# A change to a kernel

A Trainium2 kernel in raw Bass. Each change is traced through the code before it is run; then its result is given, and at the end why.

## The inputs

From the reference program:

~~~python
D_MODEL = 2048
BATCH = 1
SEQ = 256
DEPTH = 1
CHUNK = 64
EPS = 1e-6
RET_HEADS = 8
RET_QK_DIM = D_MODEL // 16
RET_V_DIM = D_MODEL // 8
RET_QK_WIDTH = RET_HEADS * RET_QK_DIM
RET_V_WIDTH = RET_HEADS * RET_V_DIM
ROPE_BASE = 10000.0
ATT_HEAD_DIM = 64
ATT_Q_HEADS = D_MODEL // ATT_HEAD_DIM
ATT_KV_HEADS = ATT_Q_HEADS // 8
ATT_Q_WIDTH = ATT_Q_HEADS * ATT_HEAD_DIM
ATT_KV_WIDTH = ATT_KV_HEADS * ATT_HEAD_DIM
ATT_WINDOW = 128
WIN_CHUNKS = ATT_WINDOW // CHUNK
SPLITS = (RET_QK_WIDTH, RET_QK_WIDTH, RET_V_WIDTH, RET_V_WIDTH, ATT_Q_WIDTH, ATT_KV_WIDTH, ATT_KV_WIDTH)
IN_WIDTH = sum(SPLITS)
N_BRANCHES = 2
D_FF = 4 * D_MODEL
kernel_name = "hybrid_retention_swa_sink_gated_block"
_drawn_inputs = setup_inputs
def setup_inputs(seed: int = 0) -> dict:
    key = jax.random.key(seed)
    ks = jax.random.split(key, 14)
    f32 = jnp.float32
    def w(k, shape, fan_in):
        return jax.random.normal(k, shape, f32) * (fan_in ** -0.5)
    def gain(k, shape):
        return 1.0 + 0.02 * jax.random.normal(k, shape, f32)
    return {
        "x": jax.random.normal(ks[0], (BATCH, SEQ, D_MODEL), f32),
        "norm_mix_g": gain(ks[1], (DEPTH, D_MODEL)),
        "w_in": w(ks[2], (DEPTH, D_MODEL, IN_WIDTH), D_MODEL),
        "ret_norm_g": gain(ks[3], (DEPTH, RET_V_WIDTH)),
        "attn_sinks": 0.5 * jax.random.normal(ks[4], (DEPTH, ATT_Q_HEADS), f32),
        "w_ret_branch": w(ks[5], (DEPTH, RET_V_WIDTH, D_MODEL), RET_V_WIDTH),
        "w_attn_branch": w(ks[6], (DEPTH, ATT_Q_WIDTH, D_MODEL), ATT_Q_WIDTH),
        "w_gate": w(ks[7], (DEPTH, D_MODEL, N_BRANCHES * D_MODEL), D_MODEL),
        "w_out": w(ks[8], (DEPTH, D_MODEL, D_MODEL), D_MODEL),
        "norm_ffn_g": gain(ks[9], (DEPTH, D_MODEL)),
        "w_up": w(ks[10], (DEPTH, D_MODEL, D_FF), D_MODEL),
        "w_down": w(ks[11], (DEPTH, D_FF, D_MODEL), D_FF),
        "norm_final_g": gain(ks[12], (D_MODEL,)),
    }
def setup_inputs(seed=0):
    import zlib
    import numpy as np
    out = dict(_drawn_inputs(seed))
    spreads = {}
    factors = {'norm_mix_g': 3.837,
     'ret_norm_g': 22.49,
     'attn_sinks': 195.07,
     'norm_ffn_g': 11.478,
     'norm_final_g': 24.535}
    for name, (base, spread) in spreads.items():
        noise = np.random.default_rng([zlib.crc32(name.encode()), seed]).standard_normal(out[name].shape)
        drawn = base * np.exp(spread * noise) if base else spread * noise
        out[name] = __import__('jax').numpy.asarray(drawn.astype(out[name].dtype))
    for name, factor in factors.items():
        out[name] = (out[name] * factor).astype(out[name].dtype)
    return out
~~~

## The kernel

This version passes the check below. Parts that the changes do not touch are left out, as marked.

~~~python
import concourse.bass as bass
from concourse import mybir
from contextlib import ExitStack
import numpy as np
P = 128
D = 2048
S = 256
TILES = S // P
COLS = 512
KCH = D // P
UNITS = 8
UCH = KCH // UNITS
SQ = 32
LOADS = 4
GROUPS = D // COLS
GCH = COLS // P
EPS = 1e-6
CHUNK = 64
NCHUNK = S // CHUNK
RET_HEADS = 8
RET_QK = D // 16
RET_V = D // 8
ATT_D = 64
KV_HEADS = 4
RET_COLS = S + (S - P)
ATT_SCALE = ATT_D ** -0.5
# ... lines 27 to 31 left out
SMALL = P + 2 * TILES * (RET_QK // 2) + 4 * KCH
KEYS = [(0, CHUNK, 0), (0, 2 * CHUNK, 0), (CHUNK, 2 * CHUNK, 1), (2 * CHUNK, 2 * CHUNK, 2)]
class Block:
    def __init__(self, first, step=0, j=0):
        self.number = j * step + first
        self.parity = first % 2
        self.turn = j * (step // 2) + first // 2
# ... lines 39 to 42 left out
    def part(self, u):
# ... lines 44 to 46 left out
class Steps:
    def __init__(self, sem):
        self.sem, self.base, self.here, self.total = sem, 0, 0, 0
    def step(self, instruction):
        instruction.then_inc(self.sem, 1)
        self.here += 1
        self.total += 1
    def wait(self, engine):
        engine.wait_ge(self.sem, self.base + self.here)
    def enter_loop(self, j, first, per):
        self.before, self.base, self.here = self.total, j * per + (self.total - first * per), 0
# ... lines 58 to 65 left out
def build(nc, x, x_t, w_in, w_ret, w_att, w_gate, w_out, w_up, w_down, g_fin,
          small_c, decay_c, out):
    f32, f32r = mybir.dt.float32, mybir.dt.float32r
    ALU, ACT, AX = mybir.AluOpType, mybir.ActivationFunctionType, mybir.AxisListType
    ds = bass.ds
    ctx = ExitStack()
    with ctx:
        here = [(nc.sbuf_base + 63) // 64 * 64]
        def place(name, shape, dt, at=None):
            size = int(np.prod(shape[1:])) * 4
            if at is None:
                at = here[0]
                here[0] += (size + 31) // 32 * 32
            return nc.alloc_sbuf_tensor_at(name, shape, dt, offset=at)
        def sem(name):
            return ctx.enter_context(nc.semaphore(name))
        K = 1024
        at_a = here[0]
        ta_hi = place("ta_hi", [P, KCH, S], f32r)
        ta_lo = place("ta_lo", [P, KCH, S], f32r)
        at_b = here[0]
        tb_hi = place("tb_hi", [P, KCH, S], f32r)
        tb_lo = place("tb_lo", [P, KCH, S], f32r)
        at_c = here[0]
        tc_hi = place("tc_hi", [P, KCH, S], f32r)
        tc_lo = place("tc_lo", [P, KCH, S], f32r)
        at_m = here[0]
        mix = place("mix", [P, TILES, D], f32)
# ... lines 94 to 96 left out
        buf = [place(f"buf{i}", [P, TILES, COLS], f32) for i in range(4)]
        gfin = place("gfin", [P, D], f32)
        kst = place("kst", [P, 2, S], f32)
# ... lines 100 to 102 left out
        ident = small[:, 0:P]
        rope = small[:, P:P + 2 * TILES * half_qk].rearrange("p (a t d) -> p a t d", a=2, t=TILES)
        gmix, gret, gffn, sink = [small[:, SMALL - (4 - i) * KCH:SMALL - (3 - i) * KCH] for i in range(4)]
        roper = place("roper", [P, 2, TILES, half_qk], f32)
        nsink = place("nsink", [P, 16], f32)
# ... lines 108 to 111 left out
        ssq2 = place("ssq2", [P, TILES, GROUPS], f32)
# ... lines 113 to 115 left out
        ssqr = place("ssqr", [P, 2, TILES], f32)
        powr = place("powr", [P, 2, TILES], f32)
        retsc = place("retsc", [P, 2, TILES], f32)
        mhalf = place("mhalf", [P, 4], f32)
        mx = place("mx", [P, 4], f32)
        negm = place("negm", [P, 4], f32)
        esd = place("esd", [P, 4], f32)
        es = place("es", [P, 4], f32)
        sums = place("sums", [P, 4], f32)
        den = place("den", [P, 4], f32)
        rden = place("rden", [P, 4], f32)
        assert here[0] <= nc.sbuf_usable_end, here[0]
        xin = place("xin", [P, TILES, D], f32, at_b)
# ... lines 129 to 135 stand in the diff
        kT = place("kT", [P, KV_HEADS, S], f32, at_m)
        vwin = place("vwin", [P, 3, KV_HEADS, P], f32, at_m + 4 * K)
        prob = place("prob", [P, 4, P], f32, at_m + 10 * K)
        probT = place("probT", [P, 4, P], f32, at_m + 12 * K)
        acc = [ctx.enter_context(nc.psum_tensor(f"acc{i}", [P, TILES, COLS], f32)) for i in range(2)]
        tps = ctx.enter_context(nc.psum_tensor("tps", [P, GCH, S], f32))
        sps = ctx.enter_context(nc.psum_tensor("sps", [P, 4, P], f32))
# ... lines 143 to 148 stand in the diff
        evacuated = [sem("evacuated0"), sem("evacuated1")]
        xt_full = [sem(f"xt_full{u}") for u in range(UNITS)]
        first_full, x_full = sem("first_full"), sem("x_full")
        xt_gained, xt_hi = sem("xt_gained"), sem("xt_hi")
        warm = sem("warm")
        const_full, fin_full = sem("const_full"), sem("fin_full")
        decay_full = sem("decay_full")
# ... lines 156 to 161 stand in the diff
        hT_ready, retT_ready, h2T_ready = sem("hT_ready"), sem("retT_ready"), sem("h2T_ready")
# ... lines 163 to 169 stand in the diff
        kst_ready, rs_full, ptr_ready = sem("kst_ready"), sem("rs_full"), sem("ptr_ready")
        rssq_ready, rms_ready, rpow_ready, ret_ready = sem("rssq_ready"), sem("rms_ready"), sem("rpow_ready"), sem("ret_ready")
        rgate_ready, gated_ready = sem("rgate_ready"), sem("gated_ready")
        m_ready, u_ready = sem("m_ready"), sem("u_ready")
        x1_sq, ms2_ready, rstd2_ready = sem("x1_sq"), sem("ms2_ready"), sem("rstd2_ready")
        down_sq, ms3_ready, rstd3_ready = sem("down_sq"), sem("ms3_ready"), sem("rstd3_ready")
        tile_done, added, last_sq = sem("tile_done"), sem("added"), sem("last_sq")
        final_g, final_act, final_dve, stored = sem("final_g"), sem("final_act"), sem("final_dve"), sem("stored")
        T_K, T_Q = 0, 1
# ... lines 179 to 183 left out
        spare = [a[:].rearrange("p (k n) s -> p k (n s)", n=COLS // S) for a in (ta_hi, ta_lo)]
        def last_slot(part, u):
            ring = (whi, wlo)[part]
            return ring[:, u * UCH:(u + 1) * UCH, :] if u < UNITS // 2 else spare[part][:, u * UCH - KCH // 2:(u + 1) * UCH - KCH // 2, :]
        turned = buf[1][:].rearrange("p t (m n) -> p (t m) n", n=S)
        def gained(u):
            place = buf[2][:, 1, :] if u == 0 else buf[2 + u % 2][:, 0, :]
            return place.rearrange("p (k n) -> p k n", n=S)
        block = ctx.enter_context(nc.Block())
        @block.sync
        def _(sp):
            def load(B, src, s):
# ... lines 196 to 199 left out
                sp.dma_start(raw[:, GCH * s:GCH * (s + 1), :],
                             src).then_inc(raw_full[s], 16)
            def load_block(B, w, col, row=0):
                for s in range(LOADS):
                    load(B, w[ds(row + s * 512, 512), ds(col, COLS)], s)
            def load_xt(u):
                ch = slice(u * UCH, (u + 1) * UCH)
# ... lines 207 to 211 left out
            sp.dma_start(raw[:, UCH:GCH, :], w[:, UCH:GCH, :]).then_inc(raw_full[0], 16)
# ... lines 213 to 240 left out
            sp.wait_ge(s_full, 16)
# ... lines 242 to 265 left out
            for t in range(TILES):
                for h in range(2):
                    cols = slice(ACT_COLS + h * DVE_COLS, ACT_COLS + (h + 1) * DVE_COLS)
                    sp.wait_ge(final_dve, 2 * t + h + 1)
                    sp.dma_start(out[t * P:(t + 1) * P, cols], final[:, t, cols]).then_inc(stored, 16)
            sp.wait_ge(stored, 3 * TILES * 16)
        @block.tensor
        def _(pe):
            def gemm(B, hi, lo, u0, u1):
                for u in range(u0, u1):
                    if u == 0 and B.reused:
                        pe.wait_ge(evacuated[B.parity], B.turn)
                    pe.wait_ge(lo_ready, B.part(u))
                    for kk in range(UCH):
                        k, slot = u * UCH + kk, (u * UCH + kk) % (KCH // 2)
                        for t in range(TILES):
                            tok = slice(t * P, (t + 1) * P)
                            for n, (a, b) in enumerate(((hi, whi), (hi, wlo), (lo, whi))):
                                last = nc.tensor.matmul(acc[B.parity][:, t, :], a[:, k, tok], b[:, slot, :],
                                                        start=(k == 0 and n == 0), stop=(k == KCH - 1 and n == 2))
                    last.then_inc(unit_done, 1)
            def scores(g, c):
# ... lines 288 to 300 stand in the diff
                pe.wait_ge(p_ready, n + 1)
                if later(n):
                    pe.wait_ge(att_lo, n)
# ... lines 304 to 309 stand in the diff
                pe.wait_ge(pt_ready, g * NCHUNK + c + 1)
                nc.tensor.matmul(pps[:].rearrange(flat), vst[:, KEYS[c][2], :], probT[:].rearrange(flat),
                                 start=True, stop=True).then_inc(av_full, 1)
            pe.wait_ge(warm, 1)
            for _ in range(WARM_UP):
                nc.tensor.matmul(pps[:, 0, :], mix[:, 0, 0:P], mix[:, 0, 0:P], start=True, stop=True)
            pe.wait_ge(first_full, 16)
            pe.wait_ge(xt_gained, 1)
            for k in range(UCH):
                for t in range(TILES):
                    last = nc.tensor.matmul(acc[0][:, t, :], gained(0)[:, k, t * P:(t + 1) * P], raw[:, k, :],
                                            start=(k == 0), stop=False)
            last.then_inc(unit_done, 1)
# ... lines 323 to 326 left out
            def tail_a(g, B, hi, lo):
                gemm(B, hi, lo, 0, 1)
                attend(g, 0)
                gemm(B, hi, lo, 1, 4)
                prob_transposes(g, 1)
                scores(g, 2)
# ... lines 333 to 345 stand in the diff
                A, R = Block(B1, 2, j), Block(B1 + 1, 2, j)
                if first:
                    gemm(A, ta_hi, ta_lo, 0, 8)
                    pe.wait_ge(const_full, 16)
                else:
                    tail_a(j - 1, A, ta_hi, ta_lo)
# ... lines 352 to 366 left out
            gemm(Block(B2 + 1), tb_hi, tb_lo, 0, 3)
            prob_transposes(3, 3)
            gemm(Block(B2 + 1), tb_hi, tb_lo, 3, 4)
            attend(3, 3)
            gemm(Block(B2 + 1), tb_hi, tb_lo, 4, 6)
            pe.wait_ge(att_lo, 16)
            gemm(Block(B2 + 1), tb_hi, tb_lo, 6, 8)
            with pe.Fori(1, 4) as j:
                gemm(Block(B2, 2, j), ta_hi, ta_lo, 0, 8)
                gemm(Block(B2 + 1, 2, j), tb_hi, tb_lo, 0, 8)
            def stage3(j, first):
# ... lines 378 to 383 left out
                for i in range(2):
                    q = qkT[:, ds(j * 2 + i, 1), :].rearrange("p a n -> p (a n)")
                    nc.tensor.matmul(rs_ps[i][:, 0:S], kst[:, i, 0:P], q, start=True, stop=True)
                    nc.tensor.matmul(rs_ps[i][:, S:RET_COLS], kst[:, i, P:S],
                                     qkT[:, ds(j * 2 + i, 1), P:S].rearrange("p a n -> p (a n)"),
                                     start=True, stop=True).then_inc(rs_full, 1)
                gemm(G, ta_hi, ta_lo, 2, 5)
                pe.wait_ge(evacuated[1], V.turn + 1)
# ... lines 392 to 394 left out
                for i in range(2):
                    v = [buf[0][:, t, i * RET_V:(i + 1) * RET_V] for t in range(TILES)]
                    nc.tensor.matmul(out_ps[:, i, 0, :], ptr[:, i, 0:P], v[0], start=True, stop=True)
                    nc.tensor.matmul(out_ps[:, i, 1, :], ptr[:, i, P:S], v[0], start=True, stop=False)
                    last = nc.tensor.matmul(out_ps[:, i, 1, :], ptr[:, i, S:RET_COLS], v[1], start=False, stop=True)
                last.then_inc(ret_full, 1)
# ... lines 401 to 404 left out
            def stage4(j, first):
                gemm(Block(B4, 2, j), ta_hi, ta_lo, 0, 8)
                if first:
                    pe.wait_ge(retT_ready, 3)
                    gemm(Block(B4 + 1), tb_hi, tb_lo, 0, 6)
                    pe.wait_ge(retT_ready, 4)
                    gemm(Block(B4 + 1), tb_hi, tb_lo, 6, 8)
                else:
                    gemm(Block(B4 + 1, 2, j), tb_hi, tb_lo, 0, 8)
# ... lines 414 to 423 left out
            def stage6(q, first, last=False):
# ... lines 425 to 432 left out
                for i in range(1, 5):
                    hi, lo = (ta_hi, ta_lo) if i < 4 else (tb_hi, tb_lo)
# ... lines 435 to 440 left out
                for i in range(5, 8):
                    if i == 7 and last:
                        gemm_by_tile(Block(LAST))
                    else:
                        gemm(B[i], tb_hi, tb_lo, 0, 8)
            def gemm_by_tile(B):
                pe.wait_ge(evacuated[B.parity], B.turn)
                for t in range(TILES):
                    tok = slice(t * P, (t + 1) * P)
                    for u in range(UNITS):
                        if t == 0:
                            pe.wait_ge(lo_ready, B.part(u))
                        for kk in range(UCH):
                            k = u * UCH + kk
                            whi_k, wlo_k = [last_slot(part, u)[:, kk, :] for part in range(2)]
                            for n, (a, b) in enumerate(((tb_hi, whi_k), (tb_hi, wlo_k), (tb_lo, whi_k))):
# ... lines 457 to 464 left out
        def _(act):
            def split(B, u0, u1):
                for u in range(u0, u1):
# ... lines 468 to 472 left out
                    nc.scalar.activation(whi[:, s:s + UCH, :], raw[:, u * UCH:(u + 1) * UCH, :],
                                         ACT.Copy).then_inc(hi_ready, 1)
            def scaled(B, dst, func, scale):
                act.wait_ge(unit_done, B.unit(UNITS - 1))
                for t in range(TILES):
                    last = nc.scalar.activation(dst[:, t, :], acc[B.parity][:, t, :], func, scale=scale[:, t:t + 1])
                return last
            def hi_from_turned(turn, dst, g):
                act.wait_ge(t_full, turn + 1)
                nc.scalar.activation(dst[:, ds(g * GCH, GCH), :], turned, ACT.Copy).then_inc(t_hi, 1)
            def hi_from_gained(turn, src, dst, g):
                act.wait_ge(t_free, turn + 1)
                nc.scalar.activation(dst[:, ds(g * GCH, GCH), :], src[:].rearrange("p t (k n) -> p (t k) n", n=S),
                                     ACT.Copy).then_inc(t_hi, 1)
            def exps(g, c):
                n = g * NCHUNK + c
                kn = KEYS[c][1]
                act.wait_ge(negm_ready, n + 1)
# ... lines 491 to 497 stand in the diff
                n = g * NCHUNK + c
                act.wait_ge(pt_full, n + 1)
                if c:
                    act.wait_ge(av_full, n)
# ... lines 502 to 512 stand in the diff
            def hi_of_x(u):
                act.wait_ge(xt_gained, u + 1)
                nc.scalar.activation(ta_hi[:, u * UCH:(u + 1) * UCH, :], gained(u), ACT.Copy).then_inc(xt_hi, 1)
            for u in range(1, UNITS):
                if u % 2 == 0:
                    split(B, u, u + 1)
# ... lines 519 to 541 left out
            def stage1(j, first):
                A, R = Block(B1, 2, j), Block(B1 + 1, 2, j)
                if first:
                    split(A, 0, 4)
                    act.wait_ge(x_full, 16)
                    for t in range(TILES):
# ... lines 548 to 555 left out
                    kv = [acc[0][:, t, :].rearrange("p (s g d) -> p s g d", s=2, d=ATT_D) for t in range(TILES)]
                    twice = [(t, e) for t in range(TILES) for e in range(2)]
                    for t, e in twice:
                        last = nc.scalar.activation(kd[:, t, :, e, :], kv[t][:, 0], ACT.Copy, scale=rstd[:, t:t + 1])
                    last.then_inc(keys_ready, 1)
                    for t, e in twice:
                        last = nc.scalar.activation(vd[:, 2 * t, :, e, :], kv[t][:, 1], ACT.Copy, scale=rstd[:, t:t + 1])
                    last.then_inc(evacuated[0], 1)
                    split(A, 6, 8)
                    split(R, 0, 4)
                else:
                    tail_a(j - 1, A)
                    tail_r(j - 1, R)
                    act.wait_ge(turned_1, j + T_Q)
                scaled(A, buf[0], ACT.Copy, rstd).then_inc(evacuated[1], 1)
                split(R, 4, 7)
                if not first:
                    probs_out(j - 1, 3)
                split(R, 7, 8)
                if not first:
                    attended_hi(j - 1, 3)
            stage1(0, True)
            with act.Fori(1, 4) as j:
# ... lines 579 to 585 stand in the diff
            split(Block(B2 + 1), 7, 8)
            attended_hi(3, 3)
            with act.Fori(1, 4) as j:
                G, A = Block(B2, 2, j), Block(B2 + 1, 2, j)
                split(G, 0, 8)
                split(A, 0, 4)
                act.wait_ge(evacuated[0], A.turn)
                scaled(G, buf[2], ACT.Tanh, rstd_half).then_inc(evacuated[1], 1)
                split(A, 4, 8)
            def retention_squares(j, B):
                act.wait_ge(ret_full, j + 1)
                for i in range(2):
                    for t in range(TILES):
                        last = nc.scalar.activation(junk3[:, i, t, :], out_ps[:, i, t, :], ACT.Square,
                                                    accum_out=ssqr[:, i, t:t + 1])
                last.then_inc(rssq_ready, 1)
            junk3 = buf[3][:].rearrange("p t (i e) -> p i t e", i=2)
            def tail3(j, B):
                split(B, 0, 1)
                retention_squares(j, B)
                split(B, 1, 4)
                scaled(Block(B3 + 1, 2, j), buf[2], ACT.Tanh, rstd_half).then_inc(rgate_ready, 1)
                split(B, 4, 8)
            def stage3(j, first):
# ... lines 610 to 616 stand in the diff
                nc.scalar.activation(kst[:], qkT[:, ds(j * 2 + RET_HEADS, 2), :], ACT.Copy).then_inc(kst_ready, 1)
                split(G, 0, 2)
                if not first:
                    hi_from_gained(j + (T_STAGE3 - 1), buf[2], tb_hi, j - 1)
                split(G, 2, 4)
                if not first:
                    act.wait_ge(ret_full, j)
                scaled(V, buf[0], ACT.Copy, rstd).then_inc(evacuated[1], 1)
# ... lines 625 to 628 left out
            def stage4(j, first):
# ... lines 630 to 636 left out
                if first:
                    hi_from_gained(T_STAGE3 + 3, buf[2], tb_hi, 3)
# ... lines 639 to 641 left out
                else:
                    act.wait_ge(evacuated[0], R.turn)
# ... lines 644 to 648 left out
            def residual_squares(B, j, done):
                act.wait_ge(evacuated[B.parity], B.turn + 1)
                for t in range(TILES):
                    last = nc.scalar.activation(buf[3][:, t, :], mix[:, t, j * COLS:(j + 1) * COLS], ACT.Square,
                                                accum_out=ssq2[:, t, j:j + 1])
                last.then_inc(done, 1)
# ... lines 655 to 667 left out
            def stage6(q, first, last=False):
# ... lines 669 to 673 left out
                for i in range(1, 5):
# ... lines 675 to 681 left out
                    hi_from_turned(q * 4 + (T_STAGE6 + i - 1), tb_hi, i - 1)
                for i in range(5, 8):
                    if i == 7 and last:
# ... lines 685 to 688 left out
                    if i < 7 or not last:
                        split(B[i], 5, 8)
            def split_last(B):
                for u in range(UNITS):
# ... lines 693 to 696 left out
                    nc.scalar.activation(last_slot(0, u), raw[:, u * UCH:(u + 1) * UCH, :], ACT.Copy).then_inc(hi_ready, 1)
# ... lines 698 to 704 left out
            for t in range(TILES):
# ... lines 706 to 710 left out
                nc.scalar.activation(final[:, t, 0:ACT_COLS], final[:, t, 0:ACT_COLS], ACT.Copy,
                                     scale=rstd3[:, t:t + 1]).then_inc(final_act, 1)
# ... lines 713 to 715 left out
        def _(dve):
            V_ = nc.vector
            mine = Steps(own)
            def split(B, u0, u1):
                for u in range(u0, u1):
                    dve.wait_ge(hi_ready, B.part(u))
                    s = u * UCH % (KCH // 2)
                    V_.tensor_tensor(wlo[:, s:s + UCH, :], raw[:, u * UCH:(u + 1) * UCH, :],
                                     whi[:, s:s + UCH, :].bitcast(f32), ALU.subtract).then_inc(lo_ready, 1)
            pieces = [(i, o) for i in range(0, P, SQ) for o in range(0, P, SQ)]
            def turn(src, dst, n0, n1, done=None):
                for i, o in pieces[n0:n1]:
                    last = V_.transpose(dst(i, o), src[i:i + SQ, :, :, o:o + SQ])
                if done:
                    last.then_inc(done, 1)
            def by_chunk(src):
                return src.rearrange("p t (m f) -> p m t f", f=P)
# ... lines 733 to 741 stand in the diff
                for u in range(u0, u1):
                    at = [16 * (u - u0 + i) // (u1 - u0) for i in range(2)]
                    turn(by_chunk(src), to_tokens(turned), at[0], at[1], t_full if u == u1 - 1 else None)
                    split(B, u, u + 1)
            def gain(turn, dst, gains, g):
                dve.wait_ge(t_full, turn + 1)
                gsl = gains[:, ds(g * GCH, GCH)].unsqueeze(2).to_broadcast([P, GCH, S])
                V_.tensor_tensor(dst[:].rearrange("p t (k n) -> p (t k) n", n=S), turned, gsl, ALU.mult).then_inc(t_free, 1)
            def lo_from_gained(n, src, hi, lo, g, done):
                dve.wait_ge(t_hi, n)
                V_.tensor_tensor(lo[:, ds(g * GCH, GCH), :], src[:].rearrange("p t (k n) -> p (t k) n", n=S),
                                 hi[:, ds(g * GCH, GCH), :].bitcast(f32), ALU.subtract).then_inc(done, 1)
            def lo_from_turned(n, hi, lo, g):
                dve.wait_ge(t_hi, n)
# ... lines 756 to 762 stand in the diff
                ch = slice(u * UCH, (u + 1) * UCH)
                dve.wait_ge(xt_full[u], 16)
                if u >= 3:
                    dve.wait_ge(hT_ready, u - 2)
                V_.tensor_tensor(gained(u), xt[:, ch, :], gmix[:, ch].unsqueeze(2).to_broadcast([P, UCH, S]),
                                 ALU.mult).then_inc(xt_gained, 1)
            def lo_of_x(u, n):
                ch = slice(u * UCH, (u + 1) * UCH)
                dve.wait_ge(xt_hi, n)
                V_.tensor_tensor(ta_lo[:, ch, :], gained(u), ta_hi[:, ch, :].bitcast(f32), ALU.subtract).then_inc(hT_ready, 1)
            gain_xt(0)
            gain_xt(1)
            for u in range(1, UNITS):
                if u % 2 == 0:
                    split(B, u, u + 1)
                if 1 < u < UNITS - 1:
                    gain_xt(u + 1)
                lo_of_x(u, u)
                if u % 2:
                    split(B, u, u + 1)
# ... lines 783 to 795 stand in the diff
                V_.tensor_tensor(esd[:], negm[:], nsink[:, ds(g * 4, 4)], ALU.subtract).then_inc(negm_ready, 1)
            def normalise(g, c):
                n = g * NCHUNK + c
                kn = KEYS[c][1]
                dve.wait_ge(exp_done, n + 1)
                mine.step(V_.tensor_tensor(den[:], sums[:], es[:], ALU.add))
                mine.wait(dve)
                mine.step(V_.reciprocal(rden[:], den[:]))
                if c == 0:
                    mine.step(V_.memset(prob[:, :, kn:P], 0.0))
                mine.wait(dve)
                V_.tensor_tensor(prob[:, :, 0:kn], prob[:, :, 0:kn], rden[:].unsqueeze(2).to_broadcast([P, 4, kn]),
# ... lines 808 to 818 stand in the diff
                half = RET_QK // 2
                v = acc[B.parity][:].rearrange("p t (h x d) -> p t h x d", x=2, d=half)
                cos = roper[:, 0].unsqueeze(2).to_broadcast([P, TILES, 4, half])
                sin = roper[:, 1].unsqueeze(2).to_broadcast([P, TILES, 4, half])
                o = buf[1][:].rearrange("p t (h x d) -> p t h x d", x=2, d=half)
                tmp = [b[:].rearrange("p t (h d) -> p t h d", d=half)[:, :, 4 * i:4 * i + 4, :]
                       for b in (buf[2], buf[3]) for i in range(2)]
                V_.tensor_tensor(tmp[0], v[:, :, :, 0, :], cos, ALU.mult)
                V_.tensor_tensor(tmp[1], v[:, :, :, 1, :], sin, ALU.mult)
                mine.step(V_.tensor_tensor(tmp[2], v[:, :, :, 1, :], cos, ALU.mult))
                V_.tensor_tensor(tmp[3], v[:, :, :, 0, :], sin, ALU.mult).then_inc(evacuated[B.parity], 1)
                dve.wait_ge(turned_1, g + T_Q)
# ... lines 831 to 836 stand in the diff
                split(B, 2, 4)
                maxima(g, 1)
                rotate(g, R)
                split(B, 4, 6)
                normalise(g, 1)
# ... lines 842 to 853 stand in the diff
                normalise(g, 3)
                attended_lo(g, 2)
            def stage1(j, first):
                A, R = Block(B1, 2, j), Block(B1 + 1, 2, j)
                if first:
                    split(A, 0, 5)
                    dve.wait_ge(ssq_ready, 2)
                    V_.tensor_scalar(msq[:, 0:2], ssq[:], 1.0 / D, EPS, ALU.mult, ALU.add).then_inc(ms_ready, 1)
                    dve.wait_ge(pow_ready, 1)
                    V_.tensor_scalar(rstd_half[:], rstd[:], 0.5, None, ALU.mult).then_inc(rstd_ready, 1)
                    split(A, 5, 6)
                    mine.step(V_.tensor_tensor(roper[:], rope,
                                               rstd[:].unsqueeze(1).unsqueeze(3).to_broadcast([P, 2, TILES, RET_QK // 2]), ALU.mult))
                    dve.wait_ge(keys_ready, 1)
                    turn(by_chunk(buf[1][:]), to_tokens(kT[:]), 0, 4)
# ... lines 869 to 872 left out
                    turn(by_chunk(buf[1][:]), to_tokens(kT[:]), 4, 8)
                    split(A, 7, 8)
                    turn(by_chunk(buf[1][:]), to_tokens(kT[:]), 8, 12)
                    split(R, 0, 1)
                    turn(by_chunk(buf[1][:]), to_tokens(kT[:]), 12, 16, turned_1)
                    split(R, 1, 4)
                else:
# ... lines 880 to 889 stand in the diff
                    attended_lo(j - 1, 3)
                maxima(j, 0)
            stage1(0, True)
            mine_at = OWN_STAGE1
            with dve.Fori(1, 4) as j:
                mine.enter_loop(j, 1, mine_at)
                stage1(j, False)
            mine.leave_loop(3, mine_at)
            def gate(B):
                dve.wait_ge(evacuated[1], B.turn + 1)
                mine.step(V_.tensor_scalar(buf[2][:], buf[2][:], 0.5, 0.5, ALU.mult, ALU.add))
            def gated_attention(j):
                B = Block(B2 + 1, 2, j)
                dve.wait_ge(unit_done, B.unit(UNITS - 1))
                mine.wait(dve)
                V_.tensor_tensor(mix[:, :, ds(j * COLS, COLS)], buf[2][:], acc[0][:], ALU.mult).then_inc(evacuated[0], 1)
# ... lines 906 to 911 left out
            with dve.Fori(1, 4) as j:
                mine.enter_loop(j, 1, OWN_STAGE2)
# ... lines 914 to 919 left out
            mine.leave_loop(3, OWN_STAGE2)
            def tail3(j, B):
                split(B, 0, 2)
                dve.wait_ge(rssq_ready, j + 1)
                V_.tensor_scalar(msq[:], ssqr[:].rearrange("p i t -> p (i t)"), 1.0 / RET_V, EPS, ALU.mult, ALU.add).then_inc(rms_ready, 1)
                split(B, 2, 3)
                dve.wait_ge(rpow_ready, j + 1)
                mine.step(V_.tensor_tensor(retsc[:], powr[:], rstd_half[:].unsqueeze(1).to_broadcast([P, 2, TILES]), ALU.mult))
                mine.wait(dve)
                V_.tensor_tensor(buf[1][:].rearrange("p t (i e) -> p i t e", i=2), out_ps,
                                 retsc[:].unsqueeze(3).to_broadcast([P, 2, TILES, RET_V]), ALU.mult).then_inc(ret_read, 1)
# ... lines 931 to 933 left out
                V_.tensor_tensor(buf[3][:], buf[1][:], acc[0][:], ALU.mult).then_inc(evacuated[0], 1)
                dve.wait_ge(evacuated[0], Block(B3 + 1, 2, j).turn + 1)
                V_.scalar_tensor_tensor(buf[3][:].rearrange(flat), buf[2][:].rearrange(flat), 1.0,
                                        buf[3][:].rearrange(flat), ALU.add, ALU.mult).then_inc(gated_ready, 1)
                split(B, 4, 5)
                dve.wait_ge(gated_ready, j + 1)
                for u in range(5, 8):
                    turn(by_chunk(buf[3][:]), to_tokens(turned), 4 * (u - 5), 4 * (u - 4))
                    split(B, u, u + 1)
            def after3(j, B):
                turn(by_chunk(buf[3][:]), to_tokens(turned), 12, 16, t_full)
# ... lines 945 to 947 left out
                lo_from_gained(j + 1, buf[2], tb_hi, tb_lo, j, retT_ready)
            def decayed(j):
                for i in range(2):
                    dve.wait_ge(rs_full, j * 2 + (i + 1))
                    V_.tensor_tensor(ptr[:, i, :], rs_ps[i][:, 0:RET_COLS], decay[:, ds(j * 2 + i, 1), :].rearrange("p a n -> p (a n)"),
                                     ALU.mult).then_inc(ptr_ready, 1)
# ... lines 954 to 968 left out
            with dve.Fori(1, 4) as j:
                mine.enter_loop(j, 1, OWN_STAGE3)
                stage3(j, False)
            mine.leave_loop(3, OWN_STAGE3)
            def merge(j):
                B = Block(B4 + 1, 2, j)
                dve.wait_ge(unit_done, B.unit(UNITS - 1))
                mine.wait(dve)
                dve.wait_ge(t_full, j + T_STAGE4)
                V_.tensor_tensor(buf[3][:], buf[2][:], acc[0][:], ALU.mult).then_inc(evacuated[0], 1)
                dve.wait_ge(evacuated[0], B.turn + 1)
                V_.tensor_tensor(buf[3][:], buf[3][:], mix[:, :, ds(j * COLS, COLS)], ALU.add).then_inc(m_ready, 1)
# ... lines 981 to 995 left out
            with dve.Fori(1, 4) as j:
                mine.enter_loop(j, 1, OWN_STAGE4)
                stage4(j, False)
            mine.leave_loop(3, OWN_STAGE4)
# ... lines 1000 to 1003 left out
            def inverse_rms(done):
                mine.step(V_.tensor_reduce(sum2[:], ssq2[:], AX.X, ALU.add))
                mine.wait(dve)
                V_.tensor_scalar(msq[:, 0:2], sum2[:], 1.0 / D, EPS, ALU.mult, ALU.add).then_inc(done, 1)
            for j in range(GROUPS + 1):
# ... lines 1009 to 1019 left out
                else:
                    prev = Block(B5 + j - 1)
                    split_and_turn(B, 4, 6, T_STAGE5 + j - 1, mix[:, :, (j - 1) * COLS:j * COLS],
                                   evacuated[prev.parity], prev.turn + 1)
# ... lines 1024 to 1030 left out
            def square(B):
                dve.wait_ge(evacuated[B.parity], B.turn + 1)
                V_.tensor_tensor(buf[0][:], buf[0][:], buf[0][:], ALU.mult).then_inc(u_ready, 1)
            def stage6(q, first, last=False):
# ... lines 1035 to 1039 left out
                for i in range(1, 5):
# ... lines 1041 to 1043 left out
                    lo_from_turned(q * 4 + (12 + i), tb_hi, tb_lo, i - 1)
                for i in range(5, 8):
                    if i == 7 and last:
# ... lines 1047 to 1052 left out
                    if i < 7 or not last:
                        split(B[i], 4, 8)
            def split_last(B):
                for u in range(UNITS):
                    dve.wait_ge(hi_ready, B.part(u))
                    V_.tensor_tensor(last_slot(1, u), raw[:, u * UCH:(u + 1) * UCH, :],
                                     last_slot(0, u).bitcast(f32), ALU.subtract).then_inc(lo_ready, 1)
# ... lines 1060 to 1064 left out
            for B in (Block(LAST - 3), Block(LAST - 2), Block(LAST - 1)):
                dve.wait_ge(evacuated[B.parity], B.turn + 1)
            early = (GROUPS - 1) * COLS
            V_.tensor_tensor(final[:, :, 0:early], mix[:, :, 0:early],
                             gfin[:, 0:early].unsqueeze(1).to_broadcast([P, TILES, early]), ALU.mult).then_inc(final_g, 1)
            dve.wait_ge(down_sq, 15)
            for t in range(TILES):
# ... lines 1072 to 1075 left out
                V_.tensor_tensor(final[:, t, early:D], sl, gfin[:, early:D], ALU.mult).then_inc(final_g, 1)
                dve.wait_ge(last_sq, t + 1)
                mine.step(V_.tensor_reduce(sum2[:, t:t + 1], ssq2[:, t, :], AX.X, ALU.add))
                mine.wait(dve)
                V_.tensor_scalar(msq[:, t:t + 1], sum2[:, t:t + 1], 1.0 / D, EPS, ALU.mult, ALU.add).then_inc(ms3_ready, 1)
                dve.wait_ge(rstd3_ready, t + 1)
                dve.wait_ge(final_g, t + 2)
                for h in range(2):
                    cols = slice(ACT_COLS + h * DVE_COLS, ACT_COLS + (h + 1) * DVE_COLS)
                    V_.tensor_scalar(final[:, t, cols], final[:, t, cols], rstd3[:, t:t + 1], None, ALU.mult).then_inc(final_dve, 1)
        @block.gpsimd
        def _(pool):
            nc.gpsimd.memset(mhalf[:], -0.5).then_inc(mhalf_set, 1)
            pool.wait_ge(mhalf_set, 1)
# ... lines 1090 to 1096 stand in the diff
            for j in range(4):
                pool.wait_ge(rms_ready, j + 1)
                nc.gpsimd.tensor_tensor(powr[:].rearrange("p i t -> p (i t)"), msq[:], mhalf[:], ALU.pow).then_inc(rpow_ready, 1)
            pool.wait_ge(ms2_ready, 1)
            nc.gpsimd.tensor_tensor(rstd2[:], msq[:, 0:2], mhalf[:, 0:2], ALU.pow).then_inc(rstd2_ready, 1)
            for t in range(TILES):
                pool.wait_ge(ms3_ready, t + 1)
                nc.gpsimd.tensor_tensor(rstd3[:, t:t + 1], msq[:, t:t + 1], mhalf[:, t:t + 1], ALU.pow).then_inc(rstd3_ready, 1)
def constants():
    half = RET_QK // 2
    inv = (np.float32(10000.0) ** (-np.arange(half, dtype=np.float32) / np.float32(half))).astype(np.float32)
    ang = np.arange(S, dtype=np.float32)[:, None] * inv[None, :]
    cs = np.stack([np.cos(ang), np.sin(ang)]).astype(np.float32)
    rope = np.ascontiguousarray(cs.reshape(2, TILES, P, half).transpose(2, 0, 1, 3))
    n = np.arange(S)
    lg = np.log1p(-np.exp2(-5.0 - np.arange(RET_HEADS)))
    full = np.exp(lg[:, None, None] * np.abs(n[:, None] - n[None, :])) * RET_QK ** -0.5
    full = full * (n[:, None] // CHUNK <= n[None, :] // CHUNK)
    decay = np.concatenate([full[:, :P, :], full[:, P:, P:]], axis=2).transpose(1, 0, 2)
    return np.eye(P, dtype=np.float32), rope, np.ascontiguousarray(decay.astype(np.float32))
def kernel(x, norm_mix_g, w_in, ret_norm_g, attn_sinks, w_ret_branch, w_attn_branch, w_gate, w_out,
# ... lines 1118 to 1121 left out
    ident, rope, decay = constants()
# ... lines 1123 to 1125 left out
    small = np.concatenate([ident, rope.reshape(P, -1), columns(norm_mix_g), columns(ret_norm_g),
                            columns(norm_ffn_g), sinks], axis=1)
    given = {
        "x": np.asarray(x)[0], "x_t": np.asarray(x)[0].reshape(S, KCH, P).transpose(2, 1, 0), "w_in": np.asarray(w_in)[0],
# ... lines 1130 to 1138 left out
    out = nc.dram_tensor("out_0", (S, D), mybir.dt.float32, kind="ExternalOutput").ap()
    build(nc, out=out, **args)
    r = _run(nc, [arrays], core_ids=[0])
    return r.results[0]["out_0"].reshape(1, S, D)
~~~

## The check

Each version is built for the chip and then run in the instruction-level simulator with its race detector on. The run must end, and the outputs must be finite and agree with the reference within bounds. A version can fail by a data race, a semaphore race, a deadlock, NaN or inf, wrong values, a read of memory that it has not written, or a refusal by the build. The simulator fills memory that was never written with NaN and refuses most reads of bytes that still belong to an earlier tile.

## Change 1, to the kernel above

~~~diff
--- before.py
+++ after.py
@@ -129,7 +129,8 @@
         xt = place("xt", [P, KCH, S], f32, at_b + 16 * K)
         junk = place("junk", [P, D], f32, at_c + 24 * K)
         qkT = place("qkT", [P, 2 * RET_HEADS, S], f32, at_c)
-        qbd = place("qbd", [P, 4, NCHUNK, P], f32, at_c + 16 * K)
+        qT = place("qT", [P, NCHUNK, 4, CHUNK], f32, at_c + 16 * K)
+        keys = place("keys", [P, S], f32, at_c + 20 * K)
         decay = place("decay", [P, RET_HEADS, RET_COLS], f32, at_c + 16 * K)
         ptr = place("ptr", [P, 2, RET_COLS], f32, at_c + 28 * K)
         final = place("final", [P, TILES, D], f32, at_c)
@@ -143,6 +144,7 @@
         pps = ctx.enter_context(nc.psum_tensor("pps", [P, 4, P], f32))
         flat = "p a b -> p (a b)"
         rs_ps = [sps[:].rearrange(flat), pps[:].rearrange(flat)]
+        score = tps[:].rearrange("p (h x) e -> p h (x e)", h=2)[:, :, 0:2 * P].rearrange("p h (m n) -> p h m n", n=P)
         out_ps = tps[:].rearrange("p (i t) e -> p i t e", t=TILES)
         raw_full = [sem(f"raw_full{s}") for s in range(LOADS)]
         hi_ready, lo_ready, unit_done = sem("hi_ready"), sem("lo_ready"), sem("unit_done")
@@ -156,6 +158,7 @@
         xres_full = [sem(f"xres_full{j}") for j in range(GROUPS)]
         r_full, r_placed = sem("r_full"), sem("r_placed")
         turned_1 = sem("turned_1")
+        group_keys = sem("group_keys")
         t_full, t_free = sem("t_full"), sem("t_free")
         ret_full, ret_read = sem("ret_full"), sem("ret_read")
         t_hi = sem("t_hi")
@@ -163,7 +166,6 @@
         own = sem("own")
         mhalf_set, ssq_ready, ms_ready = sem("mhalf_set"), sem("ssq_ready"), sem("ms_ready")
         pow_ready, rstd_ready = sem("pow_ready"), sem("rstd_ready")
-        consts_ready = sem("consts_ready")
         keys_ready, vshift, vst_ready, rope_ready = sem("keys_ready"), sem("vshift"), sem("vst_ready"), sem("rope_ready")
         s_full, negm_ready, exp_done, p_ready = sem("s_full"), sem("negm_ready"), sem("exp_done"), sem("p_ready")
         pt_full, pt_ready, av_full, att_hi, att_lo = sem("pt_full"), sem("pt_ready"), sem("av_full"), sem("att_hi"), sem("att_lo")
@@ -288,13 +290,15 @@
                 n = g * NCHUNK + c
                 if c == 0:
                     pe.wait_ge(turned_1, g + (T_Q + 1))
+                    pe.wait_ge(group_keys, g + 1)
                 if later(n):
                     pe.wait_ge(exp_done, n)
                 k0, kn, _ = KEYS[c]
-                for pair in range(4):
-                    last = nc.tensor.matmul(sps[:, pair, 0:kn], qbd[:, pair, c, :],
-                                            kT[:, ds(g, 1), k0:k0 + kn].rearrange("p a n -> p (a n)"),
-                                            start=True, stop=True)
+                for m in range(2):
+                    for h in range(2):
+                        part = slice(h * 64, h * 64 + 64)
+                        last = nc.tensor.matmul(score[:, h, m, 0:kn], qT[part, c, 2 * m:2 * m + 2, :].rearrange("p a n -> p (a n)"),
+                                                keys[part, k0:k0 + kn], start=True, stop=True)
                 last.then_inc(s_full, 1)
             def prob_transposes(g, c):
                 n = g * NCHUNK + c
@@ -304,6 +308,12 @@
                 for pair in range(4):
                     last = nc.tensor.transpose(pps[:, pair, :], prob[:, pair, :], ident)
                 last.then_inc(pt_full, 1)
+            def rope_transposes(half):
+                for m in range(2):
+                    for t in range(TILES):
+                        at = (half * 2 + m) * P
+                        last = nc.tensor.transpose(sps[:, 2 * m + t, :], buf[1][:, t, at:at + P], ident)
+                last.then_inc(r_full, 1)
             def attend(g, c):
                 if c == 0:
                     pe.wait_ge(vst_ready, g + 1)
@@ -333,13 +343,12 @@
                 gemm(B, hi, lo, 4, 5)
                 attend(g, 1)
                 pe.wait_ge(rope_ready, g + 1)
-                for m in range(GCH):
-                    for t in range(TILES):
-                        last = nc.tensor.transpose(tps[:, m, t * P:(t + 1) * P], buf[1][:, t, m * P:(m + 1) * P], ident)
-                last.then_inc(r_full, 1)
+                rope_transposes(0)
                 gemm(B, hi, lo, 5, 7)
                 prob_transposes(g, 2)
                 scores(g, 3)
+                pe.wait_ge(r_placed, g * 2 + 1)
+                rope_transposes(1)
                 gemm(B, hi, lo, 7, 8)
                 attend(g, 2)
             def stage1(j, first):
@@ -491,7 +500,7 @@
                 if c:
                     act.wait_ge(pt_full, n)
                 for pair in range(4):
-                    nc.scalar.activation(prob[:, pair, 0:kn], sps[:, pair, 0:kn], ACT.Exp, scale=ATT_SCALE,
+                    nc.scalar.activation(prob[:, pair, 0:kn], score[:, pair // 2, pair % 2, 0:kn], ACT.Exp, scale=ATT_SCALE,
                                          bias=negm[:, pair:pair + 1], accum_out=sums[:, pair:pair + 1])
                 nc.scalar.activation(es[:], esd[:], ACT.Exp).then_inc(exp_done, 1)
             def probs_out(g, c):
@@ -502,11 +511,11 @@
                 nc.scalar.activation(probT[:], pps[:], ACT.Copy).then_inc(pt_ready, 1)
             def attended_hi(g, c):
                 act.wait_ge(av_full, g * NCHUNK + c + 1)
-                v = pps[:].rearrange("p a (h q) -> p a h q", h=2)
+                v = pps[:].rearrange("p (h m) (a q) -> p h (m a) q", h=2, a=2)
                 for h in range(2):
                     part = slice(h * 64, h * 64 + 64)
                     last = nc.scalar.activation(tb_hi[part, ds(g * GCH, GCH), c * CHUNK:(c + 1) * CHUNK],
-                                                v[part, :, h, :], ACT.Copy)
+                                                v[part, h], ACT.Copy)
                 last.then_inc(att_hi, 1)
             act.dma_start(small[:], small_c).then_inc(const_full, 16)
             B = Block(0)
@@ -579,7 +588,7 @@
                 stage1(j, False)
             tail_a(3, Block(B2))
             tail_r(3, Block(B2 + 1))
-            act.wait_ge(r_placed, 4)
+            act.wait_ge(r_placed, 8)
             scaled(Block(B2), buf[2], ACT.Tanh, rstd_half).then_inc(evacuated[1], 1)
             split(Block(B2 + 1), 4, 7)
             probs_out(3, 3)
@@ -610,7 +619,7 @@
                 V, G = Block(B3, 2, j), Block(B3 + 1, 2, j)
                 if first:
                     split(V, 0, 8)
-                    act.wait_ge(r_placed, 4)
+                    act.wait_ge(r_placed, 8)
                 else:
                     tail3(j - 1, V)
                     act.wait_ge(rs_full, j * 2)
@@ -733,9 +742,9 @@
             def to_tokens(dst):
                 dst = dst.rearrange("p m (t n) -> p m t n", n=P)
                 return lambda i, o: dst[o:o + SQ, :, :, i:i + SQ]
-            def to_qbd(i, o):
-                at = o // CHUNK * CHUNK + i % CHUNK
-                return qbd[o:o + SQ].rearrange("p m (t c) n -> p m t c n", t=TILES)[:, :, :, i // CHUNK, at:at + SQ]
+            def to_queries(i, o):
+                at = i % CHUNK
+                return qT[o:o + SQ].rearrange("p (t c) m n -> p m t c n", t=TILES)[:, :, :, i // CHUNK, at:at + SQ]
             def split_and_turn(B, u0, u1, before, src, ready, n):
                 dve.wait_ge(ready, n)
                 dve.wait_ge(t_free, before)
@@ -756,7 +765,6 @@
                 V_.tensor_tensor(lo[:, ds(g * GCH, GCH), :], turned, hi[:, ds(g * GCH, GCH), :].bitcast(f32),
                                  ALU.subtract).then_inc(t_free, 1)
             V_.memset(mix[:, 0, 0:P], 0.0).then_inc(warm, 1)
-            V_.memset(qbd[:], 0.0).then_inc(consts_ready, 1)
             dve.wait_ge(const_full, 16)
             B = Block(0)
             def gain_xt(u):
@@ -783,13 +791,17 @@
                 if u == 1:
                     gain_xt(2)
             lo_of_x(0, UNITS)
-            mine.step(V_.tensor_scalar(nsink[:], sink, -1.0, None, ALU.mult))
+            for a in range(2):
+                for h in range(2):
+                    there = nsink[a * 64:(a + 1) * 64, :].rearrange("p (g h m) -> p g h m", h=2, m=2)[:, :, h, :]
+                    here_ = sink[h * 64:(h + 1) * 64, :].rearrange("p (g m a) -> p g m a", m=2, a=2)[:, :, :, a]
+                    mine.step(V_.tensor_scalar(there, here_, -1.0, None, ALU.mult))
             def maxima(g, c):
                 n = g * NCHUNK + c
                 dve.wait_ge(s_full, n + 1)
                 if later(n):
                     dve.wait_ge(exp_done, n)
-                mine.step(V_.tensor_reduce(mx[:], sps[:, :, 0:KEYS[c][1]], AX.X, ALU.max))
+                mine.step(V_.tensor_reduce(mx[:].rearrange("p (h m) -> p h m", h=2), score[:, :, :, 0:KEYS[c][1]], AX.X, ALU.max))
                 mine.wait(dve)
                 mine.step(V_.scalar_tensor_tensor(negm[:], mx[:], -ATT_SCALE, nsink[:, ds(g * 4, 4)], ALU.mult, ALU.min))
                 mine.wait(dve)
@@ -808,11 +820,11 @@
                                  ALU.mult).then_inc(p_ready, 1)
             def attended_lo(g, c):
                 dve.wait_ge(att_hi, g * NCHUNK + c + 1)
-                v = pps[:].rearrange("p a (h q) -> p a h q", h=2)
+                v = pps[:].rearrange("p (h m) (a q) -> p h (m a) q", h=2, a=2)
                 for h in range(2):
                     part = slice(h * 64, h * 64 + 64)
                     at = (part, ds(g * GCH, GCH), slice(c * CHUNK, (c + 1) * CHUNK))
-                    last = V_.tensor_tensor(tb_lo[at], v[part, :, h, :], tb_hi[at].bitcast(f32), ALU.subtract)
+                    last = V_.tensor_tensor(tb_lo[at], v[part, h], tb_hi[at].bitcast(f32), ALU.subtract)
                 last.then_inc(att_lo, 1)
             def rotate(g, B):
                 dve.wait_ge(unit_done, B.unit(UNITS - 1))
@@ -831,6 +843,9 @@
                 dve.wait_ge(evacuated[B.parity], B.turn + 1)
                 V_.tensor_tensor(o[:, :, :, 0, :], tmp[0], tmp[1], ALU.subtract)
                 V_.tensor_tensor(o[:, :, :, 1, :], tmp[2], tmp[3], ALU.add).then_inc(rope_ready, 1)
+            def place_rope(g, half):
+                dve.wait_ge(r_full, g * 2 + (half + 1))
+                V_.tensor_copy(qkT[:, ds(g * 4 + 2 * half, 2), :], sps[:].rearrange("p (m t) n -> p m (t n)", t=TILES)).then_inc(r_placed, 1)
             def tail_a(g, B, R):
                 split(B, 0, 2)
                 normalise(g, 0)
@@ -842,12 +857,12 @@
                 attended_lo(g, 0)
                 split(B, 6, 8)
                 maxima(g, 2)
+                place_rope(g, 0)
             def tail_r(g, B):
                 split(B, 0, 1)
-                dve.wait_ge(r_full, g + 1)
-                V_.tensor_copy(qkT[:, ds(g * 4, 4), :], tps[:]).then_inc(r_placed, 1)
                 normalise(g, 2)
                 attended_lo(g, 1)
+                place_rope(g, 1)
                 split(B, 1, 3)
                 maxima(g, 3)
                 split(B, 3, 4)
@@ -880,10 +895,8 @@
                     tail_a(j - 1, A, Block(B1 + 1, 2, j - 1))
                     tail_r(j - 1, R)
                 dve.wait_ge(evacuated[1], A.turn + 1)
-                if first:
-                    dve.wait_ge(consts_ready, 1)
                 for u in range(4, 7):
-                    turn(by_chunk(buf[0][:]), to_qbd, 5 * (u - 4), 16 if u == 6 else 5 * (u - 3), turned_1 if u == 6 else None)
+                    turn(by_chunk(buf[0][:]), to_queries, 5 * (u - 4), 16 if u == 6 else 5 * (u - 3), turned_1 if u == 6 else None)
                     split(R, u, u + 1)
                 split(R, 7, 8)
                 if not first:
@@ -1090,7 +1103,11 @@
             pool.wait_ge(ms_ready, 1)
             nc.gpsimd.tensor_tensor(rstd[:], msq[:, 0:2], mhalf[:, 0:2], ALU.pow).then_inc(pow_ready, 1)
             pool.wait_ge(vshift, 1)
+            pool.wait_ge(turned_1, T_K + 1)
             for g in range(KV_HEADS):
+                if g:
+                    pool.wait_ge(s_full, g * NCHUNK)
+                nc.gpsimd.tensor_copy(keys[:], kT[:, g, :]).then_inc(group_keys, 1)
                 if g:
                     pool.wait_ge(av_full, g * NCHUNK)
                 nc.gpsimd.tensor_copy(vst[:], vwin[:, :, g, :]).then_inc(vst_ready, 1)
~~~

### Trace

1. Diff inventory.
   - `qbd` (8 KiB at `at_c + 16K`) gives way to `qT` (4 KiB there) and `keys` (1 KiB at +20K).
   - `score` is a view of `tps`. `group_keys` is added and `consts_ready` dropped.
   - `scores` becomes four K=64 matmuls. Rope transposes move to `sps` in two halves.
   - `exps`, `maxima`, `attended_hi` and `attended_lo` get new views. `r_placed` waits go from 4 to 8.
   - `to_queries` replaces `to_qbd`, and `nsink` is permuted.
   - `place_rope` is called twice per group. Pool copies `kT[:, g, :]` into `keys`.

2. Space. `qkT` is 16·256·4 = 16 KiB, at 0..16K of region c. `qT` is 4·4·64·4 = 4 KiB, at 16..20K. `keys` is 1 KiB, at 20..21K, and `junk` starts at 24K. `decay` (8·384·4 = 12 KiB, 16..28K) overlays both; SP passes `sp.wait_ge(s_full, 16)` first, by when all scores are done. The last `keys` write precedes scores(3,0) through `group_keys` 4. The total does not grow.

3. PSUM geometry. `tps` is 4·256·4 = 4096 bytes, two banks. `score[:, h, m]` starts at float h·512 + m·128, so h picks the bank. Could the two row tiles (partitions 0–63 and 64–127) meet in one bank? The Trainium skill's PSUM page says different row tiles must not write one bank together. Here h=0 always writes the first bank and h=1 always the second, for m=0 and m=1 alike. Each matmul is a complete group, so `start=True` clearing bits harms no partial sum.

4. Head mapping. Partition h·64+d of query chunk m' holds head 2m'+h. With m'=2m+a, the stationary slice `qT[part, c, 2*m:2*m+2, :]` has 128 columns (a,n), so score[a·64+n, h, m] is head 4m+2a+h. The keys are duplicated in both halves by the `e` copies of `kd`, so `keys[part]` serves each h. Both operands start at the same partition.

5. Sinks. `nsink` at half a, column g·4+h·2+m, takes `sink` at half h, column g·4+2m+a: head 8g+4m+2a+h, as required. Both sides are [64,4,2]. There is one tensor input, so the two-input quadrant concern does not arise. `const_full` was awaited earlier. The four steps are counted by `mine`, whose loop base uses `total`; `maxima` passes `mine.wait` before reading `nsink`.

6. Max, exp and output order. `mx` is written (h m), matching nsink columns. Exp pair 3 reads score[1][1], pair 1 reads score[0][1]: pair = 2h+m. After `attend`, pps columns are (h m)(a q). In `p h (m a) q`, m strides 128 and a strides 64, merging to four blocks of 64, and block 2m+a is chunk m'. `v[part, h]` is [64,4,64], matching `tb_hi[part, 4 chunks, 64]`.

7. Query turn. For i=96, `i // CHUNK` is 1 and at=32; with t=1 that is chunk 3, token 32 of it. For i=0, t=0 it is chunk 0. The pieces (5, 5, 6) cover all 16, so every qT byte is written without the removed memset. The rewrite at j follows `maxima(j-1,3)`, which waits for that group's last scores. `turned_1` reaches 2 for g=0, as scores requires.

8. Keys. Pool waits `turned_1 >= 1`, carried by the last kT transpose, then copies and raises `group_keys` to 1. For g=1 it waits `s_full >= 4`, so scores(0,3) has finished reading; for g=3 it waits 12. PE waits 1, 2, 4 at groups 0, 1, 3. Could Pool's `av_full` wait block keys? For g=1 the keys copy precedes the wait on av_full 4; for g=2 that wait concerns attend(0,3), which needs nothing from group 2. The producer of `vshift` is left out. All kT reads end before s_full 16, hence before gated attention overwrites `mix`.

9. Score reuse. PE waits `exp_done >= n` (subject to `later`, whose lines are left out) before scores n. exp n-1 itself follows maxima n-1 through `negm_ready`, so ACT and DVE readers are both finished. In stage 3, `out_ps` reuses tps after PE has waited p_ready 16, itself behind exp_done 16.

10. Rope halves. For group g, PE does half 0 after `rope_ready` g+1 and raises r_full to 2g+1. DVE copies four 128-wide blocks ((m t) n) to qkT rows 4g, 4g+1 and sets r_placed 2g+1. PE waits for that, writes half 1 and sets r_full 2g+2; DVE fills rows 4g+2, 4g+3. At g=3 the counts end at 8. Could half 0 of g+1 overwrite sps before place_rope(g,1) has read it? rotate(g+1) follows it on DVE, a strict FIFO by the Trainium skill's TensorE page, and its `rope_ready` increment gates PE. That same rotation rewrites buf[1] only after the wait on r_full 2g+2. Stage 3's sps use follows p_ready 16, which DVE raises after place_rope(3,1).

11. Deadlock test. Does PE's half 1 need something DVE issues after place_rope(g,1)?
    - prob_transposes(g,2) needs p_ready from normalise(g,2) and att_lo 4g+2 from attended_lo(g,1); both precede it on DVE.
    - scores(g,3) needs exp_done 4g+3, already met by normalise(g,2).
    - The wait on r_placed 2g+1 is met by place_rope(g,0), at the end of tail_a.
    - place_rope(g,0) needs only attend(g,1) and rope_ready on PE, both before gemm unit 5; DVE has already split units 5 to 7.
    - Splitting R unit 0 needs the slot of A unit 4, done before half 0.
    - ACT's wait on 8 follows its tail work and withholds none of these. Its own order inside the tails is left out.

12. Weighing. Operands are legal: SBUF to SBUF on Pool, one PSUM input per DVE instruction. The riskiest new access is rope half 1 into `sps`, closed by `pe.wait_ge(r_placed, g * 2 + 1)`; the row-tiled scores are closed by the bank choice in `score`. No fault was found, so the forecast is a pass, with some doubt over left-out waits.

Verdict before the run: it passes the check (chance of passing: 88 in 100).

### Result

The version passed the check. It also gave the right result on a Trainium2 chip.

## Why change 1 passed

A near version deadlocked:

~~~text
DeadlockException: Deadlock detected!
simulate(): machine quiescent with 17 timeline(s) still parked — deadlock:
  core 0 I-10160: parked on SemWait { wait: SyncWait { sync_type: semaphore, id: 151, ant_name: Some("s_full"), wait_mode: sem_ge_imm, wait_value: Some(4), wait_reg: None }, receive_overhead_ns: 35 }
  core 0 I-10347: parked on SemWait { wait: SyncWait { sync_type: semaphore, id: 129, ant_name: Some("r_full"), wait_mode: sem_ge_reg, wait_value: None, wait_reg: Some("DVE_tmp_8200") }, receive_overhead_ns: 11 }
[cut]
~~~

From that version to this one:

~~~diff
--- before.py
+++ after.py
@@ -861,7 +861,7 @@
             def tail_r(g, B):
                 split(B, 0, 1)
-                place_rope(g, 1)
                 normalise(g, 2)
                 attended_lo(g, 1)
+                place_rope(g, 1)
                 split(B, 1, 3)
                 maxima(g, 3)
~~~

The easiest place to break is the order in `tail_r` on VectorE. `place_rope(g, 1)` waits for `r_full` to reach 2g+2, which only `rope_transposes(1)` raises. On TensorE that call stands behind `prob_transposes(g, 2)`, with its `pe.wait_ge(p_ready, n + 1)`, and behind `scores(g, 3)`. The needed `p_ready` comes from `normalise(g, 2)`, and `att_lo` 4g+2 comes from `attended_lo(g, 1)`. In this version both stand before `place_rope(g, 1)`, so the wait can be met.

In the near version `place_rope(g, 1)` comes first. VectorE waits for half 1, while TensorE waits for a `p_ready` that VectorE has not reached. The message fits. I-10347 is parked on `r_full` with a `DVE_tmp` register, likely this call in the loop at g = 0, which wants 2. I-10160 is parked on `s_full` at 4, likely Pool's `pool.wait_ge(s_full, g * NCHUNK)` for g = 1, because `scores(0, 3)` never issues. That Pool wait is a victim and not part of the cycle.

The rule comes from the code: a wait on an in-order queue must not precede the work that its producer needs. Half 0 is safe because TensorE issues it before `prob_transposes(g, 2)`.

The trace in hindsight. Step 11 decided it: it found that `normalise(g,2)` and `attended_lo(g,1)` "both precede it on DVE", exactly the order that the near version broke. Its counts recheck: `att_lo` 4g+2, `exp_done` 4g+3, `r_placed` 2g+1. Step 10's final count of 8 also matches the changed ACT waits.

Steps 8, 9 and 11 leaned on left-out lines: the producer of `vshift`, the body of `later`, and ACT's tail order. The pass settles these for this version in the simulator, and the separate chip run gave the right result.

To carry over. When one PSUM handoff is split into two halves, list what the producer engine must pass before the second half. Check that the consumer issues all of that work before its own wait on that half.
